# A change to a kernel

A Trainium2 kernel in Tile. Each change is traced through the code before it is run; then its result is given, and at the end why.

## The inputs

From the reference program:

~~~python
D_MODEL = 1024
BATCH = 1
SEQ = 1024
DEPTH = 2
CHUNK = 64
N_MIXERS = 3
ALPHA = (2.0 * DEPTH) ** 0.25
BETA = (8.0 * DEPTH) ** -0.25
LN_EPS = 1e-5
RMS_EPS = 1e-6
SC_WIDTH = 3
MLA_HEADS = 8
QK_NOPE = 128
QK_ROPE = 64
V_HEAD = 128
Q_LORA = 3 * D_MODEL // 8
KV_LORA = D_MODEL // 4
ROPE_THETA = 10000.0
Q_BLOCK = 128
CONF_WIDTH = 31
D_FF = 4 * D_MODEL
N_A = len(range(0, DEPTH, N_MIXERS))
N_B = len(range(1, DEPTH, N_MIXERS))
N_C = len(range(2, DEPTH, N_MIXERS))
kernel_name = "hybrid_chunk_causal_deepnorm_trunk"
_drawn_inputs = setup_inputs
def setup_inputs(seed: int = 0) -> dict:
    key = jax.random.key(seed)
    ks = iter(jax.random.split(key, 40))
    D = D_MODEL
    gain = lambda shape: 1.0 + 0.02 * jax.random.normal(next(ks), shape, jnp.float32)
    bias = lambda shape: 0.02 * jax.random.normal(next(ks), shape, jnp.float32)
    return {
        "x": jax.random.normal(next(ks), (BATCH, SEQ, D), jnp.float32),
        "sc_w_in": _normal(next(ks), (N_A, D, 3 * D), D),
        "sc_conv_w": _normal(next(ks), (N_A, SC_WIDTH, D), SC_WIDTH),
        "sc_w_out": _normal(next(ks), (N_A, D, D), D, BETA),
        "mla_w_dq": _normal(next(ks), (N_B, D, Q_LORA), D),
        "mla_g_q": gain((N_B, Q_LORA)),
        "mla_w_uq": _normal(next(ks), (N_B, Q_LORA, MLA_HEADS * (QK_NOPE + QK_ROPE)), Q_LORA),
        "mla_w_dkv": _normal(next(ks), (N_B, D, KV_LORA + QK_ROPE), D),
        "mla_g_kv": gain((N_B, KV_LORA)),
        "mla_w_uk": _normal(next(ks), (N_B, KV_LORA, MLA_HEADS, QK_NOPE), KV_LORA),
        "mla_w_uv": _normal(next(ks), (N_B, KV_LORA, MLA_HEADS, V_HEAD), KV_LORA, BETA),
        "mla_w_o": _normal(next(ks), (N_B, MLA_HEADS * V_HEAD, D), MLA_HEADS * V_HEAD, BETA),
        "cf_w_pw1": _normal(next(ks), (N_C, D, 2 * D), D),
        "cf_b_pw1": bias((N_C, 2 * D)),
        "cf_dw_w": _normal(next(ks), (N_C, CONF_WIDTH, D), CONF_WIDTH),
        "cf_dw_b": bias((N_C, D)),
        "cf_norm_g": gain((N_C, D)),
        "cf_norm_b": bias((N_C, D)),
        "cf_w_pw2": _normal(next(ks), (N_C, D, D), D, BETA),
        "cf_b_pw2": bias((N_C, D)),
        "ff_w1": _normal(next(ks), (DEPTH, D, D_FF), D, BETA),
        "ff_w2": _normal(next(ks), (DEPTH, D_FF, D), D_FF, BETA),
        "ln_mix_g": gain((DEPTH, D)),
        "ln_mix_b": bias((DEPTH, D)),
        "ln_ff_g": gain((DEPTH, D)),
        "ln_ff_b": bias((DEPTH, D)),
    }
def setup_inputs(seed=0):
    import zlib
    import numpy as np
    out = dict(_drawn_inputs(seed))
    spreads = {}
    factors = {'mla_w_dq': 3.478,
     'mla_g_q': 8.0,
     'mla_w_uq': 3.49,
     'mla_w_dkv': 2.8,
     'mla_g_kv': 8.0,
     'mla_w_uk': 3.812}
    for name, (base, spread) in spreads.items():
        noise = np.random.default_rng([zlib.crc32(name.encode()), seed]).standard_normal(out[name].shape)
        drawn = base * np.exp(spread * noise) if base else spread * noise
        out[name] = __import__('jax').numpy.asarray(drawn.astype(out[name].dtype))
    for name, factor in factors.items():
        out[name] = (out[name] * factor).astype(out[name].dtype)
    return out
~~~

## The kernel

This version passes the check below.

~~~python
import concourse.bass as bass
import concourse.tile as tile
from concourse import mybir
from concourse.masks import make_identity
from concourse._compat import with_exitstack
F32 = mybir.dt.float32
F32R = mybir.dt.float32r
AF = mybir.ActivationFunctionType
ALU = mybir.AluOpType
AX = mybir.AxisListType
P = 128
T = 1024
D = 1024
NT = T // P
NK = D // P
HB = 512
HEADS = 8
DEPTH = 2
ALPHA = (2.0 * DEPTH) ** 0.25
LN_EPS = 1e-5
RMS_EPS = 1e-6
Q_LORA = 384
KV_LORA = 256
DFF = 4096
NF = DFF // P
SCALE = (128 + 64) ** -0.5
NEG = -3.0e38
GV_LN = 0
GV_CONV = 48
GV_GQ = 72
GV_GKV = 75
GV_N = 77
@with_exitstack
def trunk_kernel(ctx, tc, x, xT, w_sci, w_sco, w_lat, w_qk, w_rv, w_o, w_f1, w_f2, gvec, grow, rope, out):
    nc = tc.nc
    sb = ctx.enter_context(tc.tile_pool(name="sb", bufs=1))
    banks = []
    nb = [8]
    def psum(name):
        return tc.tile_pool(name=name, bufs=1, space=bass.MemoryType.PSUM, reuse_waits="tile")
    dr = ctx.enter_context(tc.tile_pool(name="dr", bufs=1, space=bass.MemoryType.DRAM))
    work = []
    def stage_pool(name):
        pool = tc.tile_pool(name=name, bufs=1, reuse_waits="tile")
        work.append(pool.__enter__())
        return pool
    NACT = 34
    def act1(dtype=F32R):
        return sb.tile([P, 2 * HB], dtype, tag="act", bufs=NACT, name="act")
    def act():
        t = act1()
        return t[:, 0:HB], t[:, HB:2 * HB]
    def tmp(w=T):
        return work[-1].tile([P, w], F32, tag="tmp", bufs=4, name="tmp")
    def row(w=HB):
        return work[-1].tile([P, w], F32, tag="row", bufs=4, name="row")
    def stat(w=8):
        return sb.tile([P, w], F32, tag="stat", bufs=10, name="stat")
    def xrt():
        return act1(F32)
    def psA():
        return banks[-1].tile([P, T], F32, tag="pA", bufs=2, name="pA")
    def psB():
        return banks[-1].tile([P, HB], F32, tag="pB", bufs=nb[0], name="pB")
    def split(src, hi, lo):
        nc.scalar.copy(hi, src)
        nc.vector.tensor_tensor(lo, src, hi.bitcast(F32), op=ALU.subtract)
    def wpair():
        t = work[-1].tile([P, 2 * T], F32R, tag="w", bufs=5, name="w")
        return t[:, 0:T], t[:, T:2 * T]
    def hbt():
        return work[-1].tile([P, HB], F32, tag="half", bufs=19, name="half")
    def fpair():
        t = work[-1].tile([P, 2 * HB], F32R, tag="fp", bufs=8, name="fp")
        return t[:, 0:HB], t[:, HB:2 * HB]
    def piece(src, w=T):
        wh, wl = wpair()
        for a in range(0, w, HB):
            b = min(w, a + HB)
            raw = work[-1].tile([P, HB], F32, tag="raw", bufs=2, name="raw")
            nc.sync.dma_start(raw[:, 0:b - a], src[:, a:b])
            split(raw[:, 0:b - a], wh[:, a:b], wl[:, a:b])
        return wh, wl
    def mm3(ps, lhs, rhs, first, last, go_on=False):
        (lh, ll), (rh, rl) = lhs, rhs
        nc.tensor.matmul(ps, lh, rh, start=first, stop=False, skip_group_check=go_on)
        nc.tensor.matmul(ps, lh, rl, start=False, stop=False, skip_group_check=go_on)
        nc.tensor.matmul(ps, ll, rh, start=False, stop=last, skip_group_check=go_on)
    def cols(pr, a, b):
        return pr[0][:, a:b], pr[1][:, a:b]
    ident = sb.tile([P, P], F32, name="ident")
    make_identity(nc, ident)
    ones = sb.tile([P, 1], F32, name="ones")
    nc.vector.memset(ones, 1.0)
    gv = sb.tile([P, GV_N], F32, name="gv")
    nc.gpsimd.dma_start(gv, gvec)
    eps = sb.tile([P, 1], F32, name="eps")
    nc.vector.memset(eps, LN_EPS)
    warm = stat()
    nc.scalar.activation(warm[:, 0:1], eps, AF.Sqrt)
    def proj(ps, wp, k0, nk, rhs):
        for k in range(nk):
            mm3(ps, cols(wp, k0 + k * P, k0 + (k + 1) * P), rhs[k], k == 0, k == nk - 1)
    def token_out(t, lhs, wps, xr, first):
        n = len(lhs)
        c = slice((t % 4) * P, (t % 4 + 1) * P)
        for d in range(2):
            s = slice(d * HB, (d + 1) * HB)
            ps = psB()
            for i in range(n):
                lh, ll = lhs[i]
                mm3(ps, (lh[:, c], ll[:, c]), cols(wps[i], d * HB, (d + 1) * HB), i == 0, i == n - 1)
            if first:
                nc.vector.scalar_tensor_tensor(xr[:, s], xr[:, s], ALPHA, ps, op0=ALU.mult, op1=ALU.add)
            else:
                nc.vector.tensor_tensor(xr[:, s], xr[:, s], ps, op=ALU.add)
    def newton(r, v, t):
        nc.vector.tensor_tensor(t, r, r, op=ALU.mult)
        nc.vector.tensor_tensor(t, t, v, op=ALU.mult)
        nc.vector.tensor_scalar(t, t, -0.5, 1.5, op0=ALU.mult, op1=ALU.add)
        nc.vector.tensor_tensor(r, r, t, op=ALU.mult)
    def ln_half(xr, s, d):
        st = s[:, 0:12].rearrange("p (a b) -> p a b", a=2)
        nc.vector.bn_stats(st[:, d], xr[:, d * HB:(d + 1) * HB])
    def ln_stats(xr, s=None, d=0):
        cols = (0, 1) if s is None else (d,)
        s = stat(24) if s is None else s
        st = s[:, 0:12].rearrange("p (a b) -> p a b", a=2)
        for d in cols:
            nc.vector.bn_stats(st[:, d], xr[:, d * HB:(d + 1) * HB])
        mv = s[:, 12:14]
        nc.vector.bn_aggr(mv, st)
        var, r, t = mv[:, 1:2], s[:, 14:15], s[:, 15:16]
        nc.scalar.activation(t, var, AF.Sqrt, bias=eps)
        nc.vector.reciprocal(r, t)
        nc.vector.tensor_scalar(t, var, LN_EPS, r, op0=ALU.add, op1=ALU.mult)
        nc.vector.tensor_scalar(t, t, r, -0.5, op0=ALU.mult, op1=ALU.mult)
        nc.vector.tensor_scalar(r, t, 1.5, r, op0=ALU.add, op1=ALU.mult)
        return mv[:, 0:1], r, s
    def ln_z(xr, s=None, d=0):
        mu, r, _ = ln_stats(xr, s, d)
        nc.vector.tensor_scalar(xr, xr, mu, r, op0=ALU.subtract, op1=ALU.mult)
    def ln_T(l, half, k, xrs, y, cut):
        ps = psB()
        for j in range(4):
            nc.tensor.transpose(ps[:, j * P:(j + 1) * P], xrs[half * 4 + j][:, k * P:(k + 1) * P], ident)
        nc.scalar.activation(y, ps, AF.Identity, scale=gv[:, l * 16 + k:l * 16 + k + 1],
                             bias=gv[:, l * 16 + 8 + k:l * 16 + 9 + k])
        if not cut:
            return None
        h, lo = act()
        split(y, h, lo)
        return h, lo
    def ln_rows(l, new=row):
        gr = []
        for i in range(2):
            for d in range(2):
                r = new()
                nc.gpsimd.dma_start(r, grow[2 * l + i:2 * l + i + 1, d * HB:(d + 1) * HB].broadcast_to([P, HB]))
                gr.append(r)
        return gr
    def ln_affine(xr, gr, engs):
        for d in range(2):
            s = slice(d * HB, (d + 1) * HB)
            engs[d].tensor_tensor(xr[:, s], xr[:, s], gr[d], op=ALU.mult)
            engs[d].tensor_tensor(xr[:, s], xr[:, s], gr[2 + d], op=ALU.add)
    class Stage:
        def __init__(self, keep):
            self.xt = [[None] * NK, [None] * NK]
            self.keep = keep
            self.y = [None] * NK
            self.todo = []
        def pump(self, n):
            for _ in range(min(n, len(self.todo))):
                self.todo.pop(0)()
        def add_T(self, l, half, xrs, order=range(NK)):
            def mk(k):
                def f():
                    if self.keep:
                        if self.y[k] is None:
                            self.y[k] = act1(F32)
                        y = self.y[k][:, half * HB:(half + 1) * HB]
                    else:
                        y = act1(F32)[:, 0:HB]
                    self.xt[half][k] = ln_T(l, half, k, xrs, y, not (self.keep and half and k < 4))
                return f
            self.todo += [mk(k) for k in order]
    def last_chunk(l, lhs_of, wps, xrs, first, zs):
        st = Stage(True)
        for t in range(NT):
            token_out(t, lhs_of(t), wps, xrs[t], first)
            ln_z(xrs[t])
            nc.gpsimd.dma_start(zs[t * P:(t + 1) * P], xrs[t])
            if t == 3:
                st.add_T(l, 0, xrs)
            if t > 3:
                st.pump(4)
        st.add_T(l, 1, xrs, (4, 0, 5, 1, 6, 2, 7, 3))
        return st
    NPAIR = NF // 2
    LEAD = 4
    def weight_sums(r, s1):
        (a11, a12), (a21, a22) = [(a[:, 0:HB], a[:, HB:T]) for a in r]
        nc.gpsimd.tensor_tensor(s1, a21, a22, op=ALU.add)
        nc.gpsimd.tensor_tensor(a21, a11, a21, op=ALU.subtract)
        nc.gpsimd.tensor_tensor(a11, s1, a11, op=ALU.subtract)
        nc.gpsimd.tensor_tensor(a12, a12, a11, op=ALU.subtract)
    def lead_sums(l, p, ws, after=None):
        r = [act1(F32), act1(F32)]
        s1 = hbt() if after is None else act1(F32)[:, 0:HB]
        for i in range(2):
            if after is not None:
                nc.vector.tensor_copy(r[i][:, 0:1], after)
            nc.gpsimd.dma_start(r[i], w_f1[l, p + NPAIR * i])
        weight_sums(r, s1)
        nc.gpsimd.dma_start(ws[:, 0:T], r[0])
        nc.gpsimd.dma_start(ws[:, T:T + HB], r[1][:, 0:HB])
        nc.gpsimd.dma_start(ws[:, T + HB:2 * T], s1)
    AHEAD = 6
    AHEAD2 = 4
    def ffn(l, lnl, st, zs, xa, hs, ws, out_l, finish, early=None):
        xc = {1: st.xt[0][0:4], 2: st.xt[0][4:8]}
        raw = {}
        s1w = {}
        held = {}
        def load(p):
            raw[p] = [act1(F32) for _ in range(1 if p < LEAD else 2)]
            for i, r in enumerate(raw[p]):
                nc.sync.dma_start(r, w_f1[l, p + NPAIR * i])
        def sums(p):
            s1w[p] = hbt()
            weight_sums(raw[p], s1w[p])
        def fetch(p, k):
            if k == 3:
                raw[p] = [act1(F32), None]
                nc.sync.dma_start(raw[p][0], ws[p][:, 0:T])
            else:
                raw[p][1] = act1(F32)
                nc.sync.dma_start(raw[p][1][:, 0:HB], ws[p][:, T:T + HB])
                nc.sync.dma_start(raw[p][1][:, HB:T], w_f1[l, p + NPAIR, :, HB:T])
                s1w[p] = hbt()
                nc.sync.dma_start(s1w[p], ws[p][:, T + HB:2 * T])
        def operand(p, k):
            src = s1w[p] if k == 5 else raw[p][k in (4, 7)]
            if k != 5:
                src = src[:, 0:HB] if k in (1, 6, 7) else src[:, HB:T]
            wh, wl = fpair()
            split(src, wh, wl)
            return wh, wl
        seq = [(p, k) for p in range(LEAD) for k in (1, 2)] + [(p, 3) for p in range(LEAD)]
        seq += [(p, k) for p in range(LEAD) for k in (6, 7, 5, 4)]
        seq += [(p, k) for p in range(LEAD, NPAIR) for k in (1, 2, 6, 7, 5, 3, 4)]
        ready = {}
        def ahead(n):
            while seq and len(ready) < n:
                p, k = seq.pop(0)
                if p not in raw:
                    load(p)
                if p < LEAD and k in (3, 6):
                    fetch(p, k)
                elif k == 6:
                    sums(p)
                ready[p, k] = operand(p, k)
            if not seq:
                ahead2(AHEAD - len(ready))
        chores = []
        def chore(k):
            while len(xc.get(k, ())) < 4:
                chores.pop(0)()
        def product(p, k):
            ahead(AHEAD)
            chore(k)
            wp = ready.pop((p, k))
            ps = psB()
            for j in range(4):
                mm3(ps, cols(wp, j * P, (j + 1) * P), xc[k][j], j == 0, j == 3)
            return ps
        def add(o, a, b, op=ALU.add):
            nc.vector.tensor_tensor(o, a, b, op=op)
        def begin(p):
            s1 = hbt()
            nc.scalar.copy(s1, product(p, 1))
            c11 = hbt()
            add(c11, s1, product(p, 2))
            held[p] = [s1, c11, None]
        def rest(p):
            s1, c11, c12 = held.pop(p)
            ps = product(p, 6)
            if c12 is None:
                u2 = s1
                add(u2, s1, ps)
                u3 = hbt()
                add(u3, u2, product(p, 7))
                ps = product(p, 5)
                add(u2, u2, ps)
                c22 = hbt()
                add(c22, u3, ps)
                add(u2, u2, product(p, 3))
                c12 = u2
            else:
                add(c12, c12, ps)
                u3 = s1
                add(u3, s1, ps)
                add(u3, u3, product(p, 7))
                ps = product(p, 5)
                add(c12, c12, ps)
                c22 = hbt()
                add(c22, u3, ps)
            c21 = u3
            add(c21, u3, product(p, 4), ALU.subtract)
            a11, a21, a12, a22 = c11, c12, c21, c22
            for a in (a11, a21, a22, a12):
                nc.scalar.activation(a, a, AF.Relu)
                nc.scalar.activation(a, a, AF.Square)
            s1 = hbt()
            add(s1, a21, a22)
            s2 = hbt()
            add(s2, s1, a11, ALU.subtract)
            s3 = a21
            add(s3, a11, a21, ALU.subtract)
            s4 = hbt()
            add(s4, a12, s2, ALU.subtract)
            for k, a in ((1, a11), (4, a22), (5, s1), (6, s2), (7, s3), (2, a12), (3, s4)):
                (nc.sync if p < NPAIR - 1 else nc.gpsimd).dma_start(hs[k, p], a)
        def block(k, j):
            return {11: st.y[j][:, 0:HB], 12: st.y[j][:, HB:T],
                    21: st.y[j + 4][:, 0:HB], 22: st.y[j + 4][:, HB:T]}[k]
        def combine(j):
            add(block(12, j), block(22, j), block(12, j), ALU.subtract)
            add(block(11, j), block(12, j), block(11, j))
        def cut(k, b, j):
            h, lo = act()
            split(block(b, j), h, lo)
            xc.setdefault(k, []).append((h, lo))
        def diff(k, b, j):
            a = (22, 11) if k == 5 else (11, 21)
            add(block(b, j), block(a[0], j), block(a[1], j), ALU.subtract)
            cut(k, b, j)
        chores += [lambda j=j: combine(j) for j in range(4)]
        chores += [lambda j=j: cut(6, 11, j) for j in range(4)] + [lambda j=j: cut(7, 12, j) for j in range(4)]
        chores += [lambda j=j: diff(5, 22, j) for j in range(4)] + [lambda j=j: diff(4, 21, j) for j in range(4)]
        for p in range(LEAD):
            load(p)
        for p, n in enumerate((4, 4, 0, 0)):
            begin(p)
            st.pump(n)
            if p:
                for _ in range(2 if p < 3 else 4):
                    chores.pop(0)()
        st.pump(len(st.todo))
        xc[3] = st.xt[1][4:8]
        for p in range(LEAD):
            held[p][2] = hbt()
            add(held[p][2], held[p][0], product(p, 3))
            for _ in range(2):
                chores.pop(0)()
        order2 = (1, 2, 5, 6, 3, 7, 4)
        seq2 = [(k, p) for k in order2 for p in range(NPAIR)]
        ready2 = {}
        ta, tb = {}, {}
        def part(d, p):
            if p // 2 not in d:
                d[p // 2] = act1(F32)
            return d[p // 2][:, (p % 2) * HB:(p % 2 + 1) * HB]
        lring, nleft = [], [0]
        def left(k, p, js):
            if not lring:
                lring.extend(hbt() for _ in range(6))
            n = len(js) * P
            th, tl = fpair()
            hr = lring[nleft[0] % len(lring)][:, 0:n]
            nleft[0] += 1
            nc.sync.dma_start(hr, hs[k, p][:, js[0] * P:js[0] * P + n])
            split(hr, th[:, 0:n], tl[:, 0:n])
            return th, tl
        def second(k, p):
            def block2(r, c):
                return w_f2[l, p + NPAIR * r, :, c * HB:(c + 1) * HB]
            hh = hl = None
            if k != 4:
                hr = hbt()
                nc.sync.dma_start(hr, hs[k, p])
                hh, hl = act()
                split(hr, hh, hl)
            w = hbt() if k == 2 else part(tb if k in (3, 7) else ta, p)
            if k in (1, 2, 3):
                nc.sync.dma_start(w, block2(*{1: (0, 0), 2: (1, 0), 3: (1, 1)}[k]))
            wp = act() if k == 4 else fpair()
            split(w, *wp)
            if k in (2, 5, 6, 3):
                v = hbt()
                nc.sync.dma_start(v, block2(*{2: (0, 1), 5: (1, 1), 6: (1, 0), 3: (0, 1)}[k]))
                t = part(tb if k == 3 else ta, p)
                nc.vector.tensor_tensor(t, *((t, v) if k == 3 else (v, t)), op=ALU.subtract)
            return hh, hl, wp
        def ahead2(n):
            while seq2 and len(ready2) < n:
                ready2[seq2[0]] = second(*seq2[0])
                seq2.pop(0)
        xrs = []
        gr = []
        def affine(t):
            if not gr:
                gr.extend(ln_rows(lnl, hbt))
            xr = xrt()
            nc.sync.dma_start(xr, zs[t * P:(t + 1) * P])
            ln_affine(xr, gr, (nc.gpsimd, nc.gpsimd))
            nc.sync.dma_start(xa[t * P:(t + 1) * P], xr)
        def residual(t):
            xr = xrt()
            nc.sync.dma_start(xr, xa[t * P:(t + 1) * P])
            xrs.append(xr)
        for p in range(NPAIR):
            if p >= LEAD:
                begin(p)
            if 5 <= p < 5 + NT:
                affine(p - 5)
            rest(p)
        st2 = Stage(False)
        quad = {1: (0, 0), 2: (0, 0), 5: (1, 1), 6: (0, 1), 3: (0, 1), 7: (1, 1), 4: (1, 0)}
        early_s = {}
        def done(k, j, ps):
            i, d = quad[k]
            o = xrs[4 * i + j][:, d * HB:(d + 1) * HB]
            if k in (1, 5, 6, 4):
                nc.vector.scalar_tensor_tensor(o, o, ALPHA, ps, op0=ALU.mult, op1=ALU.add)
            else:
                nc.vector.tensor_tensor(o, o, ps, op=ALU.add)
        def half_stats(t, d):
            early_s[t] = stat(24)
            ln_half(xrs[t], early_s[t], d)
        post = []
        X = Y = None
        for k in order2[:-1]:
            if k == 1:
                X = [psB() for _ in range(4)]
            elif k in (2, 5):
                Y = [psB() for _ in range(4)]
            pss = X if k in (1, 6, 7) else Y
            for p in range(NPAIR):
                ahead2(AHEAD2)
                hh, hl, wp = ready2.pop((k, p))
                for j in range(4):
                    c = slice(j * P, (j + 1) * P)
                    mm3(pss[j], (hh[:, c], hl[:, c]), wp, p == 0 and k in (1, 2, 5), p == NPAIR - 1,
                        k in (6, 3, 7))
                if k == 1 and 4 <= p < 4 + NT:
                    residual(p - 4)
                if k == 5 and p < 4:
                    half_stats(p, 0)
                if k == 7 and p % 2 == 1 and post:
                    post.pop(0)()
                elif k == 7:
                    st2.pump(1)
            ahead2(AHEAD2)
            for j in range(4):
                done(k, j, pss[j])
            if k == 3:
                Y = pss = None
                post += [lambda j=j: finish(j, xrs, early_s[j], 1) for j in range(4)]
                if out_l is not None:
                    post.append(lambda: st2.add_T(out_l, 0, xrs))
        passes = ((0, 1), (2,), (3,))
        todo = [(js, p) for js in passes for p in range(NPAIR)]
        lefts, wps = {}, {}
        for js in passes:
            for p in range(NPAIR):
                if js == passes[0]:
                    ahead2(AHEAD2)
                    wps[p] = ready2.pop((4, p))[2]
                while todo and len(lefts) < (3 if len(wps) < 8 else 7):
                    lefts[todo[0]] = left(4, todo[0][1], todo[0][0])
                    todo.pop(0)
                hh, hl = lefts.pop((js, p))
                for i, j in enumerate(js):
                    c = slice(i * P, (i + 1) * P)
                    mm3(X[j], (hh[:, c], hl[:, c]), wps[p], False, p == NPAIR - 1, True)
                if p % 4 == 1:
                    st2.pump(1)
                if p == 9:
                    for j in js:
                        half_stats(4 + j, 1)
                if early and js == passes[-1] and p in (10, 12, 14):
                    early()
            for j in js:
                done(4, j, X[j])
                finish(4 + j, xrs, early_s[4 + j], 0)
        if out_l is not None:
            st2.add_T(out_l, 1, xrs)
        return st2, xrs
    scope = psum("p0")
    banks.append(scope.__enter__())
    stage = stage_pool("s0")
    xa = dr.tile([T, D], F32, name="xa")
    zs = [dr.tile([T, D], F32, name="z%d" % i) for i in range(2)]
    hs = {(k, p): dr.tile([P, HB], F32, name="h%d_%d" % (k, p)) for k in range(1, 8) for p in range(NPAIR)}
    wss = [[dr.tile([P, 2 * T], F32, name="ws%d_%d" % (l, p)) for p in range(LEAD)] for l in range(DEPTH)]
    yd = {(c, h): dr.tile([P, HB], F32, name="yd%d_%d" % (c, h)) for c in range(NK) for h in range(2)}
    tiles = [m + c for c in range(4) for m in (8, 16, 0)]
    NU = len(tiles)
    xraw = [None] * NK
    xc = {(g, h): [] for g in range(2) for h in range(2)}
    raw, s1w, held, ready = {}, {}, {}, {}
    yt = {}
    def load_x(k, half):
        if xraw[k] is None:
            xraw[k] = act1(F32)
        nc.scalar.dma_start(xraw[k][:, half * HB:(half + 1) * HB], xT[k * P:(k + 1) * P, half * HB:(half + 1) * HB])
    def split_x(k, half):
        h, lo = act()
        split(xraw[k][:, half * HB:(half + 1) * HB], h, lo)
        xc[k // 4, half].append((h, lo))
    def load_w(u, i, a=0, b=T):
        r = raw.setdefault(u, [None, None])
        if r[i] is None:
            r[i] = act1(F32)
        nc.sync.dma_start(r[i][:, a:b], w_sci[tiles[u] + 4 * i][:, a:b])
    first = {(u, i): [fpair(), fpair()] for u, i in ((0, 0), (0, 1), (1, 0), (1, 1))}
    def first_k(k, ps):
        for (u, i), q in ps:
            mm3(q, cols(first[u, i][k // 4], (k % 4) * P, (k % 4 + 1) * P), xc[k // 4, 0][k % 4],
                k == 0, k == NK - 1)
    def first_w(q):
        sl = slice((q % 2) * 256, (q % 2) * 256 + 256)
        for u, i in first:
            wh, wl = first[u, i][q // 2]
            split(raw[u][i][:, q * 256:q * 256 + 256], wh[:, sl], wl[:, sl])
    for q in range(4):
        load_x(2 * q, 0)
        for u, i in first:
            load_w(u, i, q * 256, q * 256 + 256)
        load_x(2 * q + 1, 0)
        split_x(2 * q, 0)
        first_w(q)
        split_x(2 * q + 1, 0)
    for k in range(NK):
        load_x(k, 1)
    def begin(u, a, b):
        s1, c11 = hbt(), hbt()
        nc.scalar.copy(s1, a)
        nc.vector.tensor_tensor(c11, s1, b(), op=ALU.add)
        held[u] = [s1, c11, None]
    quad = {0: [None] * 4, 1: [None] * 4}
    def take(u, q, ps):
        quad[u][q] = hbt()
        nc.scalar.copy(quad[u][q], ps)
    def add(o, a, b, op=ALU.add):
        nc.vector.tensor_tensor(o, a, b, op=op)
    rows = {}
    def conv(c, q):
        ch = c + 4 * (q // 2)
        w = lambda i: gv[:, GV_CONV + 8 * i + ch:GV_CONV + 8 * i + ch + 1]
        v = quad[3 * c + 1][q]
        add(v, quad[3 * c][q], v, ALU.mult)
        y = hbt()
        nc.scalar.activation(y, v, AF.Identity, scale=w(2))
        stt = lambda o, a, k: nc.vector.scalar_tensor_tensor(o, a, w(k), o, op0=ALU.mult, op1=ALU.add)
        stt(y[:, 1:HB], v[:, 0:HB - 1], 1)
        stt(y[:, 2:HB], v[:, 0:HB - 2], 0)
        if q % 2:
            before = quad[3 * c + 1][q - 1]
            stt(y[:, 0:2], before[:, HB - 2:HB], 0)
            stt(y[:, 0:1], before[:, HB - 1:HB], 1)
        rows[c, q] = y
        quad[3 * c][q] = None
        if len([1 for i in range(4) if (c, i) in rows]) == 4:
            quad.pop(3 * c)
            quad.pop(3 * c + 1)
    def gates(u):
        c, i = divmod(u, 3)
        if i == 1:
            for q in range(4):
                conv(c, q)
        elif i == 2:
            b = quad.pop(u)
            for q in range(4):
                ch, half = c + 4 * (q // 2), q % 2
                y = rows.pop((c, q))
                add(y, y, b[q], ALU.mult)
                if c < 3:
                    nc.sync.dma_start(yd[ch, half], y)
                else:
                    yt[ch, half] = act()
                    split(y, *yt[ch, half])
    left_half = [(a, psB()) for a in first]
    for k in range(NK):
        first_k(k, left_half)
    for (u, i), ps in left_half:
        take(u, 2 * i, ps)
    for k in range(NK):
        split_x(k, 1)
    for q in (0, 2):
        conv(0, q)
    for u, i in first:
        ps = psB()
        for k in range(NK):
            mm3(ps, cols(first[u, i][k // 4], (k % 4) * P, (k % 4 + 1) * P), xc[k // 4, 1][k % 4], k == 0, k == NK - 1)
        take(u, 2 * i + 1, ps)
    left_half = None
    ps = None
    first.clear()
    raw.pop(0)
    raw.pop(1)
    xc[1], xc[2], xc[3] = xc[0, 0], xc[1, 0], xc[1, 1]
    xc.pop((0, 1))
    SLEAD = 3
    seq = [(u, k) for u in range(2, SLEAD + 1) for k in (1, 2)] + [(u, 3) for u in range(2, SLEAD + 1)]
    seq += [(u, k) for u in range(2, SLEAD + 1) for k in (6, 7, 5, 4)]
    seq += [(u, k) for u in range(SLEAD + 1, NU) for k in (1, 2, 6, 7, 5, 3, 4)]
    extra = []
    def operand(u, k):
        if u not in raw:
            load_w(u, 0)
        if raw[u][1] is None and k not in (1, 2):
            load_w(u, 1)
        if k == (3 if u <= SLEAD else 6):
            s1w[u] = hbt()
            weight_sums(raw[u], s1w[u])
        src = s1w[u] if k == 5 else raw[u][k in (4, 7)]
        if k != 5:
            src = src[:, 0:HB] if k in (1, 6, 7) else src[:, HB:T]
        wh, wl = fpair()
        split(src, wh, wl)
        return wh, wl
    def ahead(n):
        while seq and len(ready) < n:
            ready[seq[0]] = operand(*seq[0])
            seq.pop(0)
        if not seq:
            for _ in range(2):
                if extra:
                    extra.pop(0)()
    chores = []
    def product(u, k):
        ahead(AHEAD)
        while len(xc.get(k, ())) < 4:
            chores.pop(0)()
        wp = ready.pop((u, k))
        ps = psB()
        for j in range(4):
            mm3(ps, cols(wp, j * P, (j + 1) * P), xc[k][j], j == 0, j == 3)
        return ps
    def xblock(k, j):
        return {11: xraw[j][:, 0:HB], 12: xraw[j][:, HB:T], 21: xraw[j + 4][:, 0:HB], 22: xraw[j + 4][:, HB:T]}[k]
    def combine(j):
        add(xblock(12, j), xblock(22, j), xblock(12, j), ALU.subtract)
        add(xblock(11, j), xblock(12, j), xblock(11, j))
    def cut(k, b, j):
        h, lo = act()
        split(xblock(b, j), h, lo)
        xc.setdefault(k, []).append((h, lo))
    def diff(k, b, j):
        a = (22, 11) if k == 5 else (11, 21)
        add(xblock(b, j), xblock(a[0], j), xblock(a[1], j), ALU.subtract)
        cut(k, b, j)
    chores += [lambda j=j: combine(j) for j in range(4)]
    chores += [lambda j=j: cut(6, 11, j) for j in range(4)] + [lambda j=j: cut(7, 12, j) for j in range(4)]
    chores += [lambda j=j: diff(5, 22, j) for j in range(4)] + [lambda j=j: diff(4, 21, j) for j in range(4)]
    def rest(u):
        s1, c11, c12 = held.pop(u)
        ps = product(u, 6)
        if c12 is None:
            u2 = s1
            add(u2, s1, ps)
            u3 = hbt()
            add(u3, u2, product(u, 7))
            ps = product(u, 5)
            add(u2, u2, ps)
            c22 = hbt()
            add(c22, u3, ps)
            add(u2, u2, product(u, 3))
            c12 = u2
        else:
            add(c12, c12, ps)
            u3 = s1
            add(u3, s1, ps)
            add(u3, u3, product(u, 7))
            ps = product(u, 5)
            add(c12, c12, ps)
            c22 = hbt()
            add(c22, u3, ps)
        c21 = u3
        add(c21, u3, product(u, 4), ALU.subtract)
        quad[u] = [c11, c12, c21, c22]
    for u in range(2, SLEAD + 1):
        begin(u, product(u, 1), lambda: product(u, 2))
        for _ in range(4):
            chores.pop(0)()
    for u in range(2, SLEAD + 1):
        held[u][2] = hbt()
        add(held[u][2], held[u][0], product(u, 3))
        for _ in range(2):
            chores.pop(0)()
        conv(0, 2 * (u - 2) + 1)
    def weight(i, new):
        wh, wl = new(), new()
        for a in (0, HB):
            r = hbt()
            nc.sync.dma_start(r, w_sco[i, :, a:a + HB])
            split(r, wh[:, a:a + HB], wl[:, a:a + HB])
        return wh, wl
    def fp1():
        return work[-1].tile([P, 2 * HB], F32R, tag="fp", bufs=8, name="fp")
    def get_y(c, half):
        r = hbt()
        nc.sync.dma_start(r, yd[c, half])
        yt[c, half] = act()
        split(r, *yt[c, half])
    one, two = (0, 4, 1, 5), (2, 6, 3, 7)
    wso = {}
    for c in one:
        extra.append(lambda c=c: wso.setdefault(c, weight(c, act1)))
        extra.append(lambda c=c: get_y(c, 0))
    done_sums = []
    for u in range(2, NU):
        if u in (6, 7, 9, 10):
            lead_sums(0, len(done_sums), wss[0][len(done_sums)])
            done_sums.append(u)
        if u > SLEAD:
            begin(u, product(u, 1), lambda: product(u, 2))
        rest(u)
        gates(u)
    while extra:
        extra.pop(0)()
    xrs = [xrt() for _ in range(NT)]
    for t in range(NT):
        nc.gpsimd.dma_start(xrs[t], x[t * P:(t + 1) * P])
    for t in range(NT):
        if t < 4:
            get_y(one[t], 1)
        else:
            c = two[t - 4]
            wso[c] = weight(c, fp1)
            if c % 4 < 3:
                get_y(c, 0)
                get_y(c, 1)
        token_out(t, [yt[c, t // 4] for c in one], [wso[c] for c in one], xrs[t], True)
    st = last_chunk(0, lambda t: [yt[c, t // 4] for c in two], [wso[c] for c in two], xrs, False, zs[0])
    stage.__exit__(None, None, None)
    stage = stage_pool("s1")
    spill = dr.tile([T, D], F32, name="spill")
    def keep_z(t, xrs, s, d):
        ln_z(xrs[t], s, d)
        nc.gpsimd.dma_start(spill[t * P:(t + 1) * P], xrs[t])
    lw = []
    def early_lat():
        wh, wl = act1(), act1()
        for a in (0, HB):
            raw = work[-1].tile([P, HB], F32, tag="half", bufs=19, name="half")
            nc.scalar.dma_start(raw, w_lat[len(lw), :, a:a + HB])
            split(raw, wh[:, a:a + HB], wl[:, a:a + HB])
        lw.append((wh, wl))
    st, xrs = ffn(0, 0, st, zs[0], xa, hs, wss[0], 1, keep_z, early_lat)
    stage.__exit__(None, None, None)
    stage = stage_pool("s2")
    XT = st.xt
    lat = {}
    acc = {}
    def latent(i, half, wp):
        ps = psB()
        proj(ps, wp, 0, NK, XT[half])
        if i == 5:
            return ps
        hs = slice(half * HB, (half + 1) * HB)
        if half == 0:
            lat[i] = act1(F32)
            if i in (0, 3):
                acc[i // 3] = act1(F32)
        lat[i, half] = lat[i][:, hs]
        nc.scalar.copy(lat[i, half], ps)
        a = acc[i // 3][:, hs]
        if i in (0, 3):
            nc.scalar.activation(a, ps, AF.Square)
        else:
            sq = tmp(HB)
            nc.scalar.activation(sq, ps, AF.Square)
            nc.vector.tensor_tensor(a, a, sq, op=ALU.add)
    def rms_rstd(g, half, n):
        ps = psB()
        for j in range(4):
            c = half * HB + j * P
            nc.tensor.matmul(ps[:, j:j + 1], acc[g][:, c:c + P], ones, start=True, stop=True)
        s = stat(24)
        v, r, t = s[:, 0:4], s[:, 4:8], s[:, 8:12]
        nc.vector.tensor_scalar(v, ps[:, 0:4], 1.0 / n, RMS_EPS, op0=ALU.mult, op1=ALU.add)
        nc.scalar.activation(t, v, AF.Sqrt)
        nc.vector.reciprocal(r, t)
        newton(r, v, t)
        return r
    def rms_scale(rs, half, ids, gcol):
        r = psB()
        for j in range(4):
            nc.tensor.matmul(r[:, j * P:(j + 1) * P], rs[:, j:j + 1].broadcast_to([P, P]), ident,
                             start=True, stop=True)
        o = []
        for j, i in enumerate(ids):
            y = tmp(HB)
            nc.vector.scalar_tensor_tensor(y, lat[i, half], gv[:, gcol + j:gcol + j + 1], r,
                                           op0=ALU.mult, op1=ALU.mult)
            h, lo = act()
            split(y, h, lo)
            o.append((h, lo))
        return o
    for i in range(3):
        latent(i, 0, lw[i])
        st.pump(4)
    for i in range(3):
        latent(i, 1, lw[i])
        lead_sums(1, i, wss[1][i], lat[i, 1][:, 0:1])
    ropes = []
    for i in range(2):
        for half in range(2):
            r = row()
            nc.gpsimd.dma_start(r, rope[i, :, half * HB:(half + 1) * HB])
            ropes.append(r)
    def rotate(ps, half):
        ab = tmp()
        a, b = ab[:, 0:HB], ab[:, HB:T]
        for j in range(4):
            k = j ^ 1
            nc.scalar.copy(b[j * 32:(j + 1) * 32], ps[k * 32:(k + 1) * 32])
        nc.vector.tensor_tensor(a, ropes[half], ps, op=ALU.mult)
        nc.vector.tensor_tensor(b, b, ropes[2 + half], op=ALU.mult)
        nc.vector.tensor_tensor(a, a, b, op=ALU.add)
        return a
    lw = [piece(w_lat[i]) for i in range(3, 6)]
    kpe = []
    latent(3, 0, lw[0])
    lead_sums(1, 3, wss[1][3], lat[3, 0][:, 0:1])
    rs = [rms_rstd(0, half, Q_LORA) for half in range(2)]
    latent(3, 1, lw[0])
    cq = [rms_scale(rs[half], half, (0, 1, 2), GV_GQ) for half in range(2)]
    for half in range(2):
        latent(4, half, lw[1])
    for half in range(2):
        ps = latent(5, half, lw[2])
        if half == 0:
            rs = [rms_rstd(1, i, KV_LORA) for i in range(2)]
        h, lo = act()
        split(rotate(ps, half), h, lo)
        kpe.append((h, lo))
    ckv = [rms_scale(rs[half], half, (3, 4), GV_GKV) for half in range(2)]
    hw = {}
    qn, kn, qp, vv = {}, {}, {}, {}
    def evac(ps):
        h, lo = act()
        split(ps, h, lo)
        return h, lo
    def load_qk(h):
        hw["qk", h] = piece(w_qk[h], 640)
    def load_rv(j):
        hw["rv", j] = piece(w_rv[j], 896)
    def do_q(h, half):
        ps = psB()
        proj(ps, hw["qk", h], 0, 3, cq[half])
        qn[h, half] = evac(ps)
    def do_k(h, half):
        ps = psB()
        proj(ps, hw["qk", h], 384, 2, ckv[half])
        kn[h, half] = evac(ps)
    def do_rope(j, half):
        ps = psB()
        proj(ps, hw["rv", j], 0, 3, cq[half])
        a = rotate(ps, half)
        for e in range(2):
            s, o = slice(64 * e, 64 * e + 64), slice(64 - 64 * e, 128 - 64 * e)
            if half == 0:
                qp[2 * j + e] = act1()
            t = qp[2 * j + e][:, half * HB:(half + 1) * HB]
            nc.scalar.copy(t[s], a[s])
            nc.vector.tensor_tensor(t[o], a[s], t[s].bitcast(F32), op=ALU.subtract)
            qp[2 * j + e, half] = t
    def do_v(j, i):
        ps = psB()
        for n in range(2):
            kb = 2 * i + n
            for k in range(2):
                ch, cl = ckv[kb // 4][k]
                c = slice((kb % 4) * P, (kb % 4 + 1) * P)
                mm3(ps[:, n * 256:(n + 1) * 256], (ch[:, c], cl[:, c]),
                    cols(hw["rv", j], 384 + 256 * k, 640 + 256 * k), k == 0, k == 1)
        vv[j, i] = evac(ps)
    def proj_units(h):
        u = [lambda: load_qk(h)]
        if h % 2 == 0:
            u.append(lambda: load_rv(h // 2))
        u += [lambda half=half: do_q(h, half) for half in range(2)]
        if h % 2 == 0:
            u += [lambda half=half: do_rope(h // 2, half) for half in range(2)]
        u += [lambda half=half: do_k(h, half) for half in range(2)]
        if h % 2 == 0:
            u += [lambda i=i: do_v(h // 2, i) for i in range(4)]
        return u
    def score(h, qb):
        L = (qb + 1) * P
        ps = psB() if L <= HB else psA()
        c = slice((qb % 4) * P, (qb % 4 + 1) * P)
        qh, ql = (a[:, c] for a in qn[h, qb // 4])
        qr = qp[h, qb // 4][:, c]
        for half in range(2):
            n = min(max(L - half * HB, 0), HB)
            if n == 0:
                continue
            n = max(n, 256)
            o = ps[:, half * HB:half * HB + n]
            kh, kl = (a[:, 0:n] for a in kn[h, half])
            rh, rl = (a[:, 0:n] for a in kpe[half])
            nc.tensor.matmul(o, qh, kh, start=True, stop=False)
            nc.tensor.matmul(o, qh, kl, start=False, stop=False)
            nc.tensor.matmul(o, ql, kh, start=False, stop=False)
            nc.tensor.matmul(o, qr, rh, start=False, stop=False)
            nc.tensor.matmul(o, qr, rl, start=False, stop=True)
        nc.vector.memset(ps[0:64, L - 64:L], NEG)
        s = stat()
        nc.vector.reduce_max(s[:, 0:1], ps[:, 0:L], axis=AX.X)
        nc.vector.tensor_scalar(s[:, 1:2], s[:, 0:1], -SCALE, None, op0=ALU.mult)
        p = tmp()
        nc.scalar.activation(p[:, 0:L], ps[:, 0:L], AF.Exp, bias=s[:, 1:2], scale=SCALE, accum_out=s[:, 2:3])
        nc.vector.reciprocal(s[:, 3:4], s[:, 2:3])
        nc.vector.tensor_scalar(p[:, 0:L], p[:, 0:L], s[:, 3:4], None, op0=ALU.mult)
        return p
    pt = {}
    def transp(h, qb, p):
        g = qb // 2
        o = (qb % 2) * P
        if (h, g) not in pt:
            pt[h, g] = []
            for _ in range((2 * g + 1) // 4 + 1):
                a, b = wpair()
                pt[h, g].append((a.rearrange("p (k q) -> p k q", k=4), b.rearrange("p (k q) -> p k q", k=4)))
            kb = 2 * g + 1
            for a in pt[h, g][kb // 4]:
                nc.gpsimd.memset(a[:, kb % 4, 0:P].bitcast(F32), 0.0)
        for q4 in range(0, qb + 1, 4):
            n = min(4, qb + 1 - q4)
            ps = psB()
            for j in range(n):
                nc.tensor.transpose(ps[:, j * P:(j + 1) * P], p[:, (q4 + j) * P:(q4 + j + 1) * P], ident)
            a, b = pt[h, g][q4 // 4]
            src = ps[:, 0:n * P].rearrange("p (k q) -> p k q", k=n)
            split(src, a[:, 0:n, o:o + P], b[:, 0:n, o:o + P])
    oT = {}
    def pv(h, g):
        if h not in oT:
            oT[h] = xrt()
        ps = psB()
        n = 2 * g + 2
        e = (h % 2) * P
        for kb in range(n):
            vh, vl = vv[h // 2, kb // 2]
            c = slice((kb % 2) * 256 + e, (kb % 2) * 256 + e + P)
            a, b = pt[h, g][kb // 4]
            mm3(ps[:, 0:256], (vh[:, c], vl[:, c]), (a[:, kb % 4], b[:, kb % 4]), kb == 0, kb == n - 1)
        nc.scalar.copy(oT[h][:, g * 256:(g + 1) * 256], ps[:, 0:256])
    for f in proj_units(0):
        f()
    nxt = proj_units(1)
    for _ in range(3):
        nxt.pop(0)()
    scope.__exit__(None, None, None)
    scope = psum("p1")
    banks.append(scope.__enter__())
    nb[0] = 4
    units = [(h, qb) for h in range(HEADS) for qb in range(NT)]
    ot = {}
    wo = []
    xrs = []
    def split_o(h):
        for half in range(2):
            ot[h, half] = evac(oT[h][:, half * HB:(half + 1) * HB])
    def residual(gr):
        xr = xrt()
        t = len(xrs)
        nc.gpsimd.dma_start(xr, spill[t * P:(t + 1) * P])
        ln_affine(xr, gr, (nc.vector, nc.gpsimd))
        xrs.append(xr)
    def out_units():
        gr = ln_rows(1)
        u = [lambda h=h: split_o(h) for h in range(4)]
        u += [lambda: wo.append(piece(w_o[len(wo)])) for _ in range(4)]
        for t in range(NT):
            u.append(lambda: residual(gr))
            u.append(lambda t=t: token_out(t, [ot[i, t // 4] for i in range(4)], wo, xrs[t], True))
        return u
    ps_ = {}
    fill = []
    pend = []
    LAG = 2
    def turn(j):
        h, qb = units[j]
        transp(h, qb, ps_.pop(j))
        if qb % 2 == 1:
            pend.append((h, qb // 2))
    for i, (h, qb) in enumerate(units):
        if qb == 0:
            while fill:
                fill.pop(0)()
            fill = nxt if h == 0 else proj_units(h + 1) if h + 1 < HEADS else out_units()
        ps_[i] = score(h, qb)
        for _ in range(3):
            if fill:
                fill.pop(0)()
        while pend:
            pv(*pend.pop(0))
        if i >= LAG:
            turn(i - LAG)
    for j in range(len(units) - LAG, len(units)):
        turn(j)
        while pend:
            pv(*pend.pop(0))
    while fill:
        fill.pop(0)()
    scope.__exit__(None, None, None)
    scope = psum("p2")
    banks.append(scope.__enter__())
    nb[0] = 8
    for h in range(4, 8):
        split_o(h)
    wo = [piece(w_o[4 + i]) for i in range(4)]
    st = last_chunk(2, lambda t: [ot[4 + i, t // 4] for i in range(4)], wo, xrs, False, zs[1])
    stage.__exit__(None, None, None)
    stage = stage_pool("s3")
    ogr = []
    def emit(t, xrs, s, d):
        if not ogr:
            ogr.extend(ln_rows(3, hbt))
        gr = ogr
        xr = xrs[t]
        mu, r, s = ln_stats(xr, s, d)
        nc.vector.tensor_scalar(s[:, 17:18], mu, r, -1.0, op0=ALU.mult, op1=ALU.mult)
        for d in range(2):
            c = slice(d * HB, (d + 1) * HB)
            if t == NT - 1:
                nc.vector.scalar_tensor_tensor(xr[:, c], xr[:, c], mu, gr[d], op0=ALU.subtract, op1=ALU.mult)
                nc.vector.scalar_tensor_tensor(xr[:, c], xr[:, c], r, gr[2 + d], op0=ALU.mult, op1=ALU.add)
            else:
                nc.scalar.activation(xr[:, c], xr[:, c], AF.Identity, scale=r, bias=s[:, 17:18])
                last = t >= NT // 2
                (nc.gpsimd if d and not last else nc.vector).tensor_tensor(xr[:, c], xr[:, c], gr[d], op=ALU.mult)
                (nc.vector if last else nc.gpsimd).tensor_tensor(xr[:, c], xr[:, c], gr[2 + d], op=ALU.add)
            (nc.sync if t == NT - 1 and d else nc.scalar if t == NT - 1 else nc.gpsimd).dma_start(
                out[t * P:(t + 1) * P, c], xr[:, c])
    ffn(1, 2, st, zs[1], xa, hs, wss[1], None, emit)
    stage.__exit__(None, None, None)
    scope.__exit__(None, None, None)
def layout(inputs):
    import numpy as np
    c = np.ascontiguousarray
    g = {k: np.asarray(v) for k, v in inputs.items()}
    f = np.float32
    def ktile(w):
        kk, m = w.shape
        return c(w.reshape(kk // P, P, m).transpose(1, 0, 2).reshape(P, kk // P * m))
    def mtile(w):
        kk, m = w.shape
        return c(w.reshape(kk // P, P, m // P, P).transpose(2, 1, 0, 3).reshape(m // P, P, kk))
    x = g["x"][0]
    dkv = g["mla_w_dkv"][0]
    kpe = dkv[:, KV_LORA:]
    lat = np.concatenate([g["mla_w_dq"][0], dkv[:, :KV_LORA], kpe, kpe], 1)
    uq = g["mla_w_uq"][0].reshape(Q_LORA, HEADS, 192)
    uk, uv = g["mla_w_uk"][0], g["mla_w_uv"][0]
    w_qk = np.stack([np.concatenate([ktile(uq[:, h, :P]), ktile(uk[:, h])], 1) for h in range(HEADS)])
    w_rv = np.stack([np.concatenate([ktile(uq[:, 2 * j:2 * j + 2, P:].reshape(Q_LORA, P)),
                                     ktile(uv[:, 2 * j:2 * j + 2].reshape(KV_LORA, 2 * P))], 1)
                     for j in range(HEADS // 2)])
    lns = [g["ln_mix_g"][0], g["ln_mix_b"][0], g["ln_ff_g"][0], g["ln_ff_b"][0],
           g["ln_mix_g"][1], g["ln_mix_b"][1], g["ln_ff_g"][1], g["ln_ff_b"][1]]
    col = lambda v: v.reshape(-1, P).T
    gvec = np.concatenate([col(v) for v in lns[:6]] + [col(g["sc_conv_w"][0][i]) for i in range(3)]
                          + [col(g["mla_g_q"][0]), col(g["mla_g_kv"][0])], 1)
    inv = (10000.0 ** (-np.arange(0, 64, 2, dtype=np.float64) / 64)).astype(f)
    ang = (np.arange(T, dtype=f)[:, None] * inv[None, :]).astype(np.float64)
    cos, sin = np.cos(ang).astype(f).T, np.sin(ang).astype(f).T
    rope = np.stack([np.concatenate([cos] * 4), np.concatenate([-sin, sin, -sin, sin])])
    return {
        "in_x": c(x), "in_xT": c(x.T), "in_w_sci": mtile(g["sc_w_in"][0]),
        "in_w_sco": c(g["sc_w_out"][0].reshape(NK, P, D)), "in_w_lat": mtile(lat),
        "in_w_qk": c(w_qk), "in_w_rv": c(w_rv), "in_w_o": c(g["mla_w_o"][0].reshape(NK, P, D)),
        "in_w_f1": np.stack([mtile(w) for w in g["ff_w1"]]), "in_w_f2": c(g["ff_w2"].reshape(DEPTH, NF, P, D)),
        "in_gvec": c(gvec), "in_grow": np.stack(lns), "in_rope": c(rope),
    }
def kernel(**inputs):
    import numpy as np
    import concourse.bacc as bacc
    from concourse.bass_utils import run_bass_kernel_spmd
    nc = bacc.Bacc("TRN2", target_bir_lowering=False, num_devices=1)
    arrays = layout(inputs)
    args = [nc.dram_tensor(n, a.shape, mybir.dt.from_np(a.dtype), kind="ExternalInput").ap()
            for n, a in arrays.items()]
    args.append(nc.dram_tensor("out_0", (T, D), F32, kind="ExternalOutput").ap())
    with tile.TileContext(nc) as tc:
        trunk_kernel(tc, *args)
    r = run_bass_kernel_spmd(nc, [arrays], core_ids=[0])
    return r.results[0]["out_0"].reshape(1, T, D)
~~~

## The check

Each version is built for the chip and then run in the instruction-level simulator with its race detector on. The run must end, and the outputs must be finite and agree with the reference within bounds. A version can fail by a data race, a semaphore race, a deadlock, NaN or inf, wrong values, a read of memory that it has not written, or a refusal by the build. The simulator fills memory that was never written with NaN and refuses most reads of bytes that still belong to an earlier tile. Tile gives a tile its slot at its first write; tiles of one tag take their slots in the order in which the code first writes them, while other ready work may be reordered; a deadlock over slots is found when the kernel is built.

## Change 1, to the kernel above

~~~diff
--- before.py
+++ after.py
@@ -448,7 +448,7 @@
                     residual(p - 4)
                 if k == 5 and p < 4:
                     half_stats(p, 0)
-                if k == 7 and p % 2 == 1 and post:
+                if k == 7 and p % (2 if out_l else 4) == 1 and post:
                     post.pop(0)()
                 elif k == 7:
                     st2.pump(1)
@@ -691,7 +691,6 @@
         add(held[u][2], held[u][0], product(u, 3))
         for _ in range(2):
             chores.pop(0)()
-        conv(0, 2 * (u - 2) + 1)
     def weight(i, new):
         wh, wl = new(), new()
         for a in (0, HB):
@@ -719,6 +718,9 @@
         if u > SLEAD:
             begin(u, product(u, 1), lambda: product(u, 2))
         rest(u)
+        if u == 2:
+            conv(0, 1)
+            conv(0, 3)
         gates(u)
     while extra:
         extra.pop(0)()
@@ -965,22 +967,29 @@
     ot = {}
     wo = []
     xrs = []
-    def split_o(h):
-        for half in range(2):
-            ot[h, half] = evac(oT[h][:, half * HB:(half + 1) * HB])
-    def residual(gr):
+    def split_o(h, half):
+        ot[h, half] = evac(oT[h][:, half * HB:(half + 1) * HB])
+    def residual(t, gr):
         xr = xrt()
-        t = len(xrs)
         nc.gpsimd.dma_start(xr, spill[t * P:(t + 1) * P])
         ln_affine(xr, gr, (nc.vector, nc.gpsimd))
         xrs.append(xr)
     def out_units():
         gr = ln_rows(1)
-        u = [lambda h=h: split_o(h) for h in range(4)]
-        u += [lambda: wo.append(piece(w_o[len(wo)])) for _ in range(4)]
+        u = []
+        for h in range(4):
+            u.append(lambda h=h: wo.append(piece(w_o[h])))
+            u.append(lambda h=h: split_o(h, 0))
+            if h >= 2:
+                u.append(lambda h=h: residual(h - 2, gr))
         for t in range(NT):
-            u.append(lambda: residual(gr))
             u.append(lambda t=t: token_out(t, [ot[i, t // 4] for i in range(4)], wo, xrs[t], True))
+            if t < 6:
+                u.append(lambda t=t: residual(t + 2, gr))
+            if t in (1, 2):
+                u += [lambda h=h: split_o(h, 1) for h in range(2 * t - 2, 2 * t)]
+            if t in (5, 6):
+                u += [lambda h=t - 1, half=half: split_o(h, half) for half in range(2)]
         return u
     ps_ = {}
     fill = []
@@ -1014,9 +1023,11 @@
     scope = psum("p2")
     banks.append(scope.__enter__())
     nb[0] = 8
-    for h in range(4, 8):
-        split_o(h)
-    wo = [piece(w_o[4 + i]) for i in range(4)]
+    wo = [piece(w_o[4 + i]) for i in range(2)]
+    for half in range(2):
+        for h in range(6, 8):
+            split_o(h, half)
+    wo += [piece(w_o[6 + i]) for i in range(2)]
     st = last_chunk(2, lambda t: [ot[4 + i, t // 4] for i in range(4)], wo, xrs, False, zs[1])
     stage.__exit__(None, None, None)
     stage = stage_pool("s3")
~~~

### Trace

1. The diff, hunk by hunk.
 - `ffn`, k == 7: the pop test becomes `p % (2 if out_l else 4) == 1`; it moves the `finish` calls of the second ffn.
 - `conv(0, 2 * (u - 2) + 1)` leaves the s0 lead loop. `conv(0, 1)` and `conv(0, 3)` now follow `rest(2)`. Tag "half" (19 slots).
 - `split_o` takes a half, `residual` takes t, and `out_units` is reordered and lengthened. Tags "w" (5), "act" (34), "raw", pB (4 slots in scope p1).
 - After scope p2 opens, only heads 6 and 7 are split, between two pairs of `piece` calls.

2. k == 7 pops. When `out_l` is 1 the test is unchanged. When it is None, `post` holds four `finish` lambdas, and p = 1, 5, 9, 13 gives four pops, so none is lost. The `elif` then calls `st2.pump(1)` on an empty `todo`, a loop over `min(1, 0)`. `early_s[0..3]` were made in the k == 5 pass and residuals 0 to 3 were finished by `done` for k = 1, 2, 5, 6, 3. `finish` runs before pass 4, as before. This closes.

3. Moved conv: data. `conv(0, 1)` reads `quad[1][1]`, `quad[0][1]`, and `quad[1][0]`, which `conv(0, 0)` made into the product. `conv(0, 3)` reads `quad[1][2]`, made by `conv(0, 2)`. After the fourth row, `quad.pop(0)` and `quad.pop(1)` run; `rest(2)` wrote `quad[2]` only. `gates(2)` then pops `rows[0, 0..3]`, all four present. The values are the same.

4. Moved conv: are 19 "half" slots enough? Entering `rest(2)` the live tiles are two rows, four of `quad[1]`, two of `quad[0]`, three each in `held[2]` and `held[3]`: 14, plus `s1w[3]`, which makes 15. The last use of `s1w[2]` is the split for (2, 5), drawn at `product(3, 2)`; that of `s1w[3]` is drawn at `product(2, 7)`, before `c22`. With `c22` the count is 15, and the two new y tiles make 17. That is below 19.

5. `out_units`: names and order of values. Residuals 0 and 1 come at h = 2, 3, and residual t + 2 follows `token_out` t for t < 6, so `xrs` grows 0 to 7 in order and each is appended before its use. `ot[0..3, 0]` precede token 0. `ot[0..1, 1]` come at t = 1 and `ot[2..3, 1]` at t = 2, before token 4. Heads 4 and 5 are split at t = 5 and 6, long after their `pv`. Heads 6 and 7 are split in the last hunk, so `last_chunk` finds all of `ot[4..7, half]`. The data order holds.

6. How many units run before the score loop ends? The old list had 4 splits, 4 pieces and 16 residual or token entries, 24 in all. The loop pops three per trip over i = 56 to 63, exactly 24, so old token 7 was traced in trip 63. The new list is:
 - entries 1 to 10: pieces, first-half splits, residuals 0 and 1;
 - 11 token 0, 12 residual 2, 13 token 1, 14 residual 3, 15 and 16 splits, 17 token 2, 18 residual 4, 19 and 20 splits, 21 token 3, 22 residual 5, 23 token 4, 24 residual 6;
 - 25 token 5, 26 residual 7, 27 and 28 splits of head 4, 29 token 6, 30 and 31 splits of head 5, 32 token 7.

 That is 32 entries. Entries 25 to 32 now run in the closing `while fill:`, after `turn(62)`, `turn(63)` and their `pv` calls.

7. What do those late tokens hold? Each `token_out` reads all four `wo` pieces. `piece` takes one `wpair()`, and `wpair` draws from `tag="w", bufs=5`. So four of the five slots belong to `wo[0..3]` until token 7 has read them.

8. Who else draws from "w"? `transp` does, with `for _ in range((2 * g + 1) // 4 + 1)`: one tile for g = 0 and 1, two for g = 2 and 3. By trip for head 7:
 - i = 56: piece 0 and piece 1 are traced, then `turn(54)` makes the two tiles of `pt[6, 3]`. Trip 57 traces piece 2, trip 58 piece 3. `pv(6, 3)` frees its pair without any later piece.
 - i = 58: `turn(56)` makes `pt[7, 0]` in the fifth slot; `pv(7, 0)` frees it. i = 60: `pt[7, 1]` likewise.
 - i = 62: `turn(60)` makes `pt[7, 2]`, two tiles. kb = 5, so the memset first writes the second tile, which takes the fifth slot once `pv(7, 1)` is done. The first tile, written by the split of q4 = 0, needs a sixth slot.

9. Can that sixth slot appear? The holder in the fifth slot is released by `pv(7, 2)`, whose kb = 0 to 3 read the tile still without a slot. The other four holders are released only by token 7. Does token 7 run independently, as it could in the old order? There, trip 63 traced tokens 6 and 7 before `turn(62)` and `pv(7, 2)`, so their pB tiles were first written ahead of the `pv` tile, and the pieces could go free while the blocked transposes held two pB slots.

10. In the new order the closing loop runs `turn(62)`, `pv(7, 2)`, `turn(63)`, `pv(7, 3)`, and only then tokens 5, 6 and 7. All of these take pB, with `nb[0] = 4`. Tiles of one tag are first written in code order, so token 5's pB tile comes after the pB tile of `pv(7, 2)`. Its first matmul needs `pt[7, 2]` tile 0, which needs a "w" slot, which needs token 7. The cycle is: w slot, token 7, pB order, `pv(7, 2)`, w slot.

11. Could other ready work break the cycle? The q4 = 0 transposes of qb = 4 and qb = 5 each keep a pB tile whose split cannot write tile 0 of `pt[7, 2]`. The `pt[7, 3]` tiles come later under "w", so both transposes of qb = 6 also hold pB tiles with no destination. Four slots are then held with no way out, so the pB supply runs dry as well. Reordering cannot move a first write of one tag past another, and no engine choice alters the slot totals.

12. The last hunk. Pieces 4 and 5, the splits of heads 6 and 7, and pieces 6 and 7 fit the five "w" slots once the earlier pieces go. `oT[6]` and `oT[7]` are written by earlier `pv` calls. No separate fault appears here.

13. Weighing. The conv move and the pop spacing close on counts and names. The longer unit list pushes tokens 5 to 7 behind the last transposes, while four weight pieces hold all but one "w" slot and `pt[7, 2]` needs two. The cycle does not depend on the schedule, so the forecast is a deadlock over slots, found when the kernel is built, before any value can be compared.

Verdict before the run: it deadlocks (chance of passing: 4 in 100).

### Result

The version deadlocked.

~~~text
DeadlockException: Deadlock detected!
Tile raw_12719 (needed by I-12720, InstDMACopy from kernel.py::81) is waiting for a slot of tag 'raw' (without tag= or offset=, a tile's tag is its name) of pool 's2' (bufs=2); all of that tag's slots are held by raw_12710, raw_12714.
Tile w_12440 (needed by I-12449, InstTensorCopy from kernel.py::66) is waiting for a slot of tag 'w' (without tag= or offset=, a tile's tag is its name) of pool 's2' (bufs=5); all of that tag's slots are held by w_12011, w_12023, w_12086, w_12132, w_12441.
If the tiles on a line above must be live at the same time, raise bufs= for their tag or give some of them another tag.
  line 1103, in kernel: with tile.TileContext(nc) as tc:
~~~

## Trying a fix

Steps 8 to 10 found this. w_12440 is the first tile of `pt[7, 2]`; w_12441 is its second; the other four 'w' holders are `wo[0..3]`. The 'raw' line is likely pieces 4 and 5 queued behind it. Token 7 must be traced before `turn(61)`.

~~~diff
--- before.py
+++ after.py
@@ -1007,5 +1007,5 @@
             fill = nxt if h == 0 else proj_units(h + 1) if h + 1 < HEADS else out_units()
         ps_[i] = score(h, qb)
-        for _ in range(3):
+        for _ in range(4 if h == HEADS - 1 else 3):
             if fill:
                 fill.pop(0)()
~~~

Eight trips of four pops trace all 32 entries, with token 7 in trip 63 ahead of `turn(61)`. Only the blocked transposes of qb = 4 then hold a pB slot before it, so the weight pieces go free. The new risk is token 0 traced before `pv(6, 3)`: it holds two pB slots while piece 3 waits, leaving two. Tag "act" peaks near 32 of 34. Both counts close, so a pass is likely. Chance of passing: 88 in 100.

The patched version passed the check.

The pass confirms that four pops in each trip of the last head remove the deadlock and that the count in tag "act" fits; the patched version was not run on a chip. It cures the fault for the check. Entries 25 to 32 no longer run after the score loop, which the change allowed. "Token 7 must be traced before `turn(61)`" is too strict: by the slot counts, draining `fill` before `turn(62)` would serve too. No run tested a hunk alone.

## Why change 1 failed

The check's rule decides: tiles of one tag are first written in the order in which the code writes them. So a unit that releases weight tiles cannot take its "pB" tile ahead of a `pv` traced before it, even when that `pv` waits for those same weight tiles. Before the change, 24 entries and eight trips of three pops put token 7 in trip 63, ahead of `pv(7, 2)`.

On a chip. The build stops while the instructions are being ordered, so no program exists and nothing reaches a chip.

The trace in hindsight. The forecast of the deadlock was right. Steps 6 to 10 decided it, with step 6's count (32 entries against 24) and step 8's two-tile `pt[7, 2]` the key. One detail of step 2 is false: `done` for k = 5 updates residuals 4 to 7, so residuals 0 to 3 are finished by k = 1, 2, 6 and 3; its conclusion stands. Step 9's two pB slots count one more than was traced ahead of token 7: in the old order token 7 also came before `turn(61)`, so only the blocked transpose of qb = 4 stood ahead of it. The message shows all five "w" slots held and w_12440 waiting; that four of the holders are `wo[0..3]` is read from the code. It does not name "pB", so step 11's "the pB supply runs dry as well" stays likely; step 10's ordering needs no exhaustion. The patched version keeps the conv move, the p % 4 pops and the last hunk, and its pass agrees with steps 2 to 5 and 12 in their conclusions, though it tests none of them alone.

To carry over. When a change lengthens a list of work units popped a fixed number per trip, recount which units spill past the loop, and check whether a spilled unit is the last reader of tiles holding slots that work now traced ahead of it still needs.
